# A change to a kernel

A Trainium2 kernel in raw Bass. Each change is traced through the code before it is run; then its result is given, and at the end why.

## The inputs

From the reference program:

~~~python
D_MODEL = 1024
BATCH = 1
SEQ = 256
DEPTH = 1
DEC_BATCH = 8
DEC_SEQ = 16
PAST_LEN = 256
CHUNK = 64
Q_BLOCK = 128
N_MEM = 256
H_MLA = 8
Q_LORA = 256
KV_LORA = 128
NOPE_DIM = 64
ROPE_DIM = 32
V_DIM = 64
ROPE_THETA = 10000.0
MLA_SCALE = (NOPE_DIM + ROPE_DIM) ** -0.5
H_FOX = 8
HD_FOX = 64
FOX_SCALE = HD_FOX ** -0.5
FORGET_BIAS_INIT = 3.0
H_MEM = 4
HD_MEM = 128
MEM_SCALE = HD_MEM ** -0.5
N_BRANCH = 3
N_EXPERTS = 64
TOP_K = 8
N_GROUPS = 8
TOPK_GROUPS = 4
D_EXPERT = 256
D_SHARED = 256
ROUTED_SCALE = 2.5
ALPHA = (2 * DEPTH) ** 0.25
BETA = (8 * DEPTH) ** -0.25
NORM_EPS = 1e-5
NEG_INF = -1e30
IN_WIDTHS = (Q_LORA, KV_LORA, ROPE_DIM, H_FOX * HD_FOX, H_FOX * HD_FOX, H_FOX * HD_FOX, H_FOX,
             H_MEM * HD_MEM, N_BRANCH * D_MODEL)
D_IN = sum(IN_WIDTHS)
kernel_name = "hybrid_mla_fox_memory_moe_stream_step"
~~~

The reference program's inputs, by name, type and shape:

~~~text
x_prompt: float32 [1, 256, 1024]
x_sample: float32 [8, 16, 1024]
mem_prompt: float32 [1, 256, 1024]
cache_mla_latent: float32 [1, 8, 256, 128]
cache_mla_krope: float32 [1, 8, 256, 32]
cache_fox_k: float32 [1, 8, 256, 8, 64]
cache_fox_v: float32 [1, 8, 256, 8, 64]
cache_fox_logf: float32 [1, 8, 256, 8]
cache_mem_k: float32 [1, 8, 256, 4, 128]
cache_mem_v: float32 [1, 8, 256, 4, 128]
ln1_g: float32 [1, 1024]
ln1_b: float32 [1, 1024]
w_in: float32 [1, 1024, 5544]
b_f: float32 [1, 8]
q_norm_g: float32 [1, 256]
w_q_up: float32 [1, 256, 768]
kv_norm_g: float32 [1, 128]
w_kv_up: float32 [1, 128, 1024]
w_mem_k: float32 [1, 1024, 512]
w_mem_v: float32 [1, 1024, 512]
w_br_mla: float32 [1, 512, 1024]
w_br_fox: float32 [1, 512, 1024]
w_br_mem: float32 [1, 512, 1024]
w_out: float32 [1, 1024, 1024]
ln2_g: float32 [1, 1024]
ln2_b: float32 [1, 1024]
w_router: float32 [1, 1024, 64]
router_bias: float32 [1, 64]
w_e_gate: float32 [1, 64, 1024, 256]
w_e_up: float32 [1, 64, 1024, 256]
w_e_down: float32 [1, 64, 256, 1024]
w_s_gate: float32 [1, 1024, 256]
w_s_up: float32 [1, 1024, 256]
w_s_down: float32 [1, 256, 1024]
~~~

## The kernel

This version passes the check below. Parts that the changes do not touch are left out, as marked.

~~~python
from contextlib import ExitStack
import numpy as np
import concourse.bass as bass
from concourse import mybir
F32 = mybir.dt.float32
I32 = mybir.dt.int32
ALU = mybir.AluOpType
ACT = mybir.ActivationFunctionType
AX = mybir.AxisListType.X
P = 128
D = 1024
KD = D // P
SEQ, NB, NQ, PAST, NMEM = 256, 8, 16, 256, 256
TT = 3
T = TT * P
H, HM = 8, 4
QL, KVL, RD, ND = 256, 128, 32, 64
CHUNK = 64
E, TOPK, NG, TG = 64, 8, 8, 4
FE = 256
CAP = 64
PAIRS = E // 2
CHUNK_CAP = 32
MORE = 92
FIXED = PAIRS + 1
LAST = PAIRS + MORE // 4
EARLY = PAIRS // 2 - 2
COLS = E + MORE + 16
# ... lines 29 to 49 left out
def constants():
# ... lines 51 to 76 left out
    half = RD // 2
    inv = np.float32(10000.0) ** (-np.arange(half, dtype=np.float32) / np.float32(half))
    pos = np.concatenate([np.arange(SEQ), PAST + np.arange(P) % NQ]).astype(np.float32)
# ... lines 80 to 127 left out
def plan():
# ... lines 129 to 137 left out
        for half in range(2):
# ... lines 139 to 204 left out
        for half in range(2):
            s.append(("T", "y", j, half))
    for j in range(TT):
# ... lines 208 to 231 stand in the diff
    U = units()
    PLAN = plan()
    WU = w_units()
    NW = 4
    pos_in = {}
    count = {"P": 0, "S": 0, "T": 0, "V": 0}
    for st in PLAN:
        if st[0] in count:
            pos_in[st] = count[st[0]]
            count[st[0]] += 1
    def done_at(*st):
        return pos_in[st] + 1
# ... lines 244 to 258 left out
    first_of = {"lat": 0, "fk": 2, "fv": 4, "fq": 6, "mq": 8, "mk": 10, "mv": 12, "g": 14, "br": 26, "out": 32, "s_gate": 36, "s_up": 37, "s_down": 38}
    with ExitStack() as ctx:
        def region(name, cols):
            return ctx.enter_context(nc.sbuf_tensor(name, [P, cols], F32))
        def sem(name):
            return ctx.enter_context(nc.semaphore(name))
# ... lines 265 to 267 left out
            def take(self, *shape):
                n = int(np.prod(shape))
                v = self.reg[:, self.at:self.at + n]
                self.at += n
                assert self.at <= self.cols, (self.at, self.cols)
                if len(shape) == 2:
                    v = v.rearrange("p (a b) -> p a b", b=shape[1])
                if len(shape) == 3:
                    v = v.rearrange("p (a b c) -> p a b c", b=shape[1], c=shape[2])
                return v
# ... lines 278 to 281 left out
        xT = region("xT", 3072)[:, :].rearrange("p (k t) -> p k t", k=KD)
        R_O = region("branch_out", o_cols)
        R_Y = region("merge", y_cols)
        R_W = region("weight_ring", w_cols)
        R_A = region("arena", a_cols)
        R_M = region("small", m_cols)
        idx = ctx.enter_context(nc.sbuf_tensor("idx", [P, 8], I32))
        table = ctx.enter_context(nc.sbuf_tensor("table", [1, 96], I32))
        def cc(name, rows=P):
            o, w = CST[name]
            return cst[0:rows, o:o + w]
# ... lines 293 to 345 left out
        M = Space(R_M, m_cols)
# ... lines 347 to 354 left out
        rt = M.take(3, 128)
# ... lines 356 to 373 left out
        N = Space(R_Y, y_cols)
        w_rt = N.take(KD, E)
        rb_b = N.take(E)
        sc, sel, masked, rep, mask, tmp3 = (N.take(TT, E) for _ in range(6))
        g8 = N.take(24, 8)
        gs, gm = N.take(24), N.take(24)
        TGP = R_W[:, 6144:6144 + TT * COLS * 3].rearrange("p (j x) -> p j x", j=TT)
        tgp = TGP.rearrange("p j (e c) -> p j e c", c=3)
        t8 = N.take(TT, TOPK)
        wsum = N.take(TT)
        counts, chunks, first, more_n = (N.take(1) for _ in range(4))
        over = N.take(10)
        offs = N.take(MORE)
        since, is_in, begun, shift = (N.take(MORE) for _ in range(4))
        pcol = [N.take(TT, 12) for _ in range(2)]
        info = N.take(LAST + 4, 2)
        now_info = N.take(2, 2)
        fresh = N.take(2)
        empty = N.take(1)
        XO = Space(R_O, o_cols)
        onehot = [XO.take(TT, 2, CAP) for _ in range(2)]
        after_onehot = XO.at
        xgT = [XO.take(KD, P) for _ in range(2)]
# ... lines 397 to 399 left out
        back = [XO.take(T) for _ in range(2)]
        xg = [R_M[:, mark_fr:mark_fr + D], R_W[:, 2 * D:3 * D]]
        yo = [R_W[:, i * D:(i + 1) * D] for i in range(2)]
# ... lines 403 to 408 stand in the diff
        ew_down = [v[:, 4096:6144].rearrange("p (m n) -> p m n", m=2) for v in ew]
        sh_gate, sh_upw = (R_W[:, i * 2048:(i + 1) * 2048].rearrange("p (k f) -> p k f", k=KD) for i in range(2))
# ... lines 411 to 413 left out
        ps = {r: [ctx.enter_context(nc.psum_tensor(f"ps_{r}{i}", [P, 512], F32)) for i in range(2)] for r in "PSTV"}
        done = {r: sem(f"{r}_done") for r in "PSTV"}
        free = {r: sem(f"{r}_free") for r in "PSTV"}
# ... lines 417 to 448 left out
        router_loaded = sem("router_loaded")
# ... lines 450 to 455 left out
        mask_ready = sem("mask_ready")
        count_ready = sem("count_ready")
        flag_ready = sem("flag_ready")
# ... lines 459 to 463 left out
        slots_done = sem("slots_done")
        idx_ready = sem("idx_ready")
        info_ready = sem("info_ready")
        back_ready = sem("back_ready")
# ... lines 468 to 470 left out
        xg_cleared = sem("xg_cleared")
# ... lines 472 to 480 left out
        yo_ready = sem("yo_ready")
        summed = sem("summed")
        added = sem("added")
        gathers_started = sem("gathers_started")
        now_copied = sem("now_copied")
# ... lines 486 to 491 stand in the diff
        last_added = sem("last_added")
        more_step = sem("more_step")
# ... lines 494 to 502 left out
        def if_more(eng):
            eng.wait_ge(flag_ready, 1)
# ... lines 505 to 508 left out
        tiles = [ps["V"][0], ps["V"][1], ps["S"][1]]
        block = ctx.enter_context(nc.Block())
        def w_load(eng, n):
            name, k0, c0, w = WU[n] if len(WU[n]) == 4 else WU[n] + (0, 0, 0)
            if n >= NW:
                ring = last_use[n - NW][0]
                eng.wait_ge(done[ring], done_at(*last_use[n - NW]))
# ... lines 516 to 526 left out
        def _(sp):
# ... lines 528 to 622 left out
            sp.wait_ge(done["P"], done_at("P", "sh", 3))
# ... lines 624 to 627 left out
            sp.wait_ge(flag_ready, 1)
# ... lines 629 to 647 left out
        def _(pool):
# ... lines 649 to 653 left out
            pool.wait_ge(free["P"], done_at("P", "fk", 2))
            store_pair(pool, "fox_k", fk_tok)
            pool.wait_ge(free["P"], done_at("P", "fv", 2))
            store_pair(pool, "fox_v", fv_tok)
            pool.wait_ge(free["P"], done_at("P", "mk", 1))
            pool.dma_start(flat_out("p_mem_k", 2), mk_tok).then_inc(stored, 16)
# ... lines 660 to 671 stand in the diff
                if not isinstance(n, int) or n >= 2:
                    pool.wait_ge(xg_turned, 2 * n - 2)
# ... lines 674 to 681 stand in the diff
            for n in range(2 * EARLY + 3, FIXED):
                gather(n, n % 2)
            pool.wait_ge(xg_loaded[0], 16 * (FIXED // 2 + 1))
# ... lines 685 to 694 left out
        def _(pe):
            mm = nc.tensor.matmul
            def bank(st):
                n = pos_in[st]
                if n >= 2:
                    pe.wait_ge(free[st[0]], n - 1)
                return ps[st[0]][n % 2]
            def w_wait(n):
                s = n % NW
                per = [32 if WU[m][0] == "lat" else 16 for m in range(n + 1) if m % NW == s]
                pe.wait_ge(w_loaded[s], sum(per))
                return wring[:, s]
            def tr(out, in_, n):
                return nc.tensor.transpose(out, in_, ident[0:n, 0:n])
            def tok_major(st, first, src, j, w):
                out = bank(st)
                for k in range(KD):
                    if k % 4 == 0:
                        slot = w_wait(first + k // 4)
                    last = mm(out[:, 0:w], src[:, k, j * P:(j + 1) * P], slot[:, k % 4, 0:w], start=(k == 0), stop=(k == KD - 1))
                last.then_inc(done["P"], 1)
            def feat_major(st, first, m):
                out = bank(st)
                for k in range(KD):
                    if k % 4 == 0:
                        slot = w_wait(first + k // 4)
# ... lines 721 to 791 left out
            def gate_products(n, k0):
                st = ("P", "g", n)
                out = bank(st) if k0 == 0 else ps["P"][pos_in[st] % 2]
                slot = w_wait(first_of["g"] + (n // TT) * 2 + k0 // 4)
# ... lines 796 to 798 left out
                if k0 == KD - 2:
                    last.then_inc(done["P"], 1)
            def slot_tokens(n, par, quad=False):
                w = 12 if quad else 6
                pe.wait_ge(onehot_built, n + 1)
                for j in range(TT):
# ... lines 805 to 821 stand in the diff
                if ring == "T":
                    if key[0] == "x":
                        _, j, half = key
                        pe.wait_ge(x_loaded[j], 16)
                        out = bank(st)
# ... lines 827 to 909 left out
                elif ring == "P":
                    if key[0] == "lat":
                        pe.wait_ge(free["T"], done_at("T", "x", key[1], 1))
# ... lines 913 to 915 left out
                    elif key[0] in ("mk", "mv"):
                        pe.wait_ge(free["T"], done_at("T", "mem", 1, 1))
# ... lines 918 to 920 left out
                    elif key[0] == "qr":
                        j = key[1]
                        pe.wait_ge(free["T"], done_at("T", "lat", j))
                        pe.wait_ge(up_loaded, 32)
                        out = bank(st)
                        for k in range(2):
                            wv = w_q[:, k, :].rearrange("p (h c) -> p h c", h=H)[:, :, ND:ND + RD]
# ... lines 928 to 935 left out
                    elif key[0] == "qa":
                        h = key[1]
                        pe.wait_ge(free["P"], done_at("P", "qn", h))
                        pe.wait_ge(free["T"], done_at("T", "uk", 1))
                        out = bank(st)
                        mm(out[:, 0:T], wukT[0:64, h, :], qn_up[0:64, h % 2, :], start=True, stop=True).then_inc(done["P"], 1)
# ... lines 942 to 955 stand in the diff
                    n = key[0]
# ... lines 957 to 967 stand in the diff
                        if key[1] == "p":
                            pe.wait_ge(cst_loaded, 16)
                            pe.wait_ge(logf_ready, 1)
                            mm(out[0:40, 0:256], LFn[:, 0, :], cst[:, CST["tri"][0]:CST["tri"][0] + 256], start=True, stop=False)
                            last = mm(out[0:40, P:256], LFn[:, 1, :], cc("tri"), start=False, stop=True)
# ... lines 973 to 981 left out
                    elif key[0] == "ov":
                        kind, g, i, q, rows, keys = U[key[1]]
                        pe.wait_ge(free["V"], done_at("V", "o", key[1]))
# ... lines 985 to 994 left out
                    elif key[0] == "b":
                        _, br, cb, j = key
                        pe.wait_ge(free["T"], done_at("T", "o", len(U) - 1))
                        slot = w_wait(first_of["br"] + br * 2 + cb)
# ... lines 999 to 1002 left out
                    elif key[0] == "out":
                        _, j, half = key
                        pe.wait_ge(free["T"], done_at("T", "y", j, 1))
                        out = bank(st)
                        for k in range(KD):
                            if k % 4 == 0:
# ... lines 1009 to 1029 stand in the diff
                        w_wait(first_of["s_down"])
                        out = bank(st)
                        for m in range(2):
# ... lines 1033 to 1035 left out
            def turn(n, q, count):
                pe.wait_ge(xg_loaded[q], 16 * count)
# ... lines 1038 to 1042 left out
                        last = nc.tensor.transpose(ps["T"][half][:, k * P:(k + 1) * P], xv[:, half * 4 + k, :], ident)
                    last.then_inc(xg_turned, 1)
            def step(n, q, loaded, quad=False, turned=None, listed=False, lists=None):
                pe.wait_ge(xgT_ready, 2 * n + 2)
                for sems, w, bank, finished in ((gate_loaded, ew_gate, ps["P"][0], gate_done), (up_loaded2, ew_up, ps["P"][1], up_done)):
# ... lines 1048 to 1056 left out
                pe.wait_ge(idx_ready, n + 3 if lists is None else lists)
                for m in range(2):
                    last = nc.tensor.transpose(ps["S"][0][:, m * P:(m + 1) * P], hid.rearrange("c (f m) -> c m f", m=2)[:, m, :], ident)
                last.then_inc(hid_turned, 1)
                pe.wait_ge(yo_ready, 2 * n + 2)
                pe.wait_ge(back_ready, n + 1)
# ... lines 1063 to 1072 left out
                for half in range(2):
                    pe.wait_ge(added, 6 * n + 10 + half)
                    for m in range(2):
                        for r, wide, h in strips(q, quad):
# ... lines 1077 to 1086 stand in the diff
            for n in range(2 * EARLY, PAIRS):
                step(n, n % 2, [(n % 2, 32 * (n // 2 + 1))], turned=(n + 1) // 2 + 1, listed=n + 3 < FIXED, lists=min(n + 3, FIXED))
            step(PAIRS, 0, [(0, 32 * (PAIRS // 2 + 1)), (1, 32 * (PAIRS // 2 + 1))], quad=True, lists=FIXED)
            with if_more(pe):
                for n in range(FIXED, FIXED + 2):
                    slot_tokens(n, n % 2, True)
# ... lines 1093 to 1105 left out
        def _(act):
            chain = [0]
            def link(ins):
                chain[0] += 1
                ins.then_inc(act_step, 1)
                act.wait_ge(act_step, chain[0])
# ... lines 1112 to 1122 left out
            for st in PLAN:
                ring, key = st[0], st[1:]
                if ring == "P":
# ... lines 1126 to 1166 left out
                    last.then_inc(free["P"], 1)
# ... lines 1168 to 1172 left out
                elif ring == "V" and key[0] == "b":
                    n = (key[1] * 2 + key[2]) * TT + key[3]
                    if n == 0:
                        store_gates()
                        act.wait_ge(gates_stored, 16 * 6 * TT)
                        act.wait_ge(free["V"], done_at("V", "o", len(U) - 1))
                        for m in range(2):
                            act.dma_start(egate[m], gates_dram[m]).then_inc(gates_loaded[m], 16)
                    if n + 2 < 6 * TT:
                        act.wait_ge(free["V"], done_at(*st))
# ... lines 1183 to 1191 left out
                elif ring == "S":
# ... lines 1193 to 1197 left out
                    fn(prob[n % 3][0:rows, 0:nk * P], ps["S"][n % 2][0:rows, 0:nk * P], ACT.Exp, bias=mx[0:rows, n:n + 1],
                       accum_out=sm[0:rows, n:n + 1]).then_inc(exp_ready, 1)
                    store_gates()
                elif ring == "ln1stats":
                    j = key[0]
# ... lines 1203 to 1209 stand in the diff
                act.wait_ge(gate_done, n + 1)
                fn(sil, ps["P"][0][:, 0:256], ACT.Silu).then_inc(silu_ready, 1)
                act.wait_ge(back_ready, n + 2)
                for half in range(2):
                    act.wait_ge(down_done, 2 * n + half + 1)
                    fn(yo[q][:, half * 512:(half + 1) * 512], ps["V"][half][:, :], ACT.Copy, scale=now_info[:, q, 1:2])\
                        .then_inc(yo_ready, 1)
# ... lines 1217 to 1221 left out
            act.wait_ge(yo_ready, 2 * FIXED + 2)
            with if_more(act):
# ... lines 1224 to 1226 left out
                act.wait_ge(yo_ready, 2 * LAST + 2)
# ... lines 1228 to 1233 left out
        def _(dve):
# ... lines 1235 to 1237 left out
            def link(ins):
                steps[now[0]] += 1
                ins.then_inc(now[0], 1)
                dve.wait_ge(now[0], steps[now[0]])
# ... lines 1242 to 1250 left out
            def prep(n):
# ... lines 1252 to 1255 left out
                if n >= 3:
                    dve.wait_ge(done["S"], n - 2)
                if kind == "fox" and (g == "s" or q == 0):
                    dve.wait_ge(free["V"], done_at("V", "c", g))
                if kind == "fox" and g == "p" and q == 0:
                    link(V.tensor_scalar(LH[i % 2], FX, cc("oh")[:, i:i + 1], None, ALU.mult))
                if g == "s" and kind == "fox":
                    ts = slice(256 + NQ * i, 256 + NQ * (i + 1))
# ... lines 1264 to 1269 left out
                if g == "s" and kind == "mem":
                    ts = slice(256 + NQ * i, 256 + NQ * (i + 1))
                    link(V.tensor_copy(qbd_mem[:, :, 0:NQ], mqT[:, :, ts]))
                dve.sem_inc(prep_ready, 1)
            def norm_stats(j):
# ... lines 1275 to 1277 left out
                V.bn_aggr(rt[:, 0, 2 * j:2 * j + 2], st6).then_inc(lnv_ready, 1)
            def norm_apply(j, base, ready):
                dve.wait_ge(rstd1_ready, base + j + 1)
                xv = x_sb[:, j, :]
# ... lines 1282 to 1288 stand in the diff
                link(V.tensor_tensor(sel, sc, rb_b.unsqueeze(1).to_broadcast([P, TT, E]), ALU.add))
                for j in range(TT):
                    for g in range(NG):
                        ins = V.max(g8[:, j * NG + g, :], sel[:, j, g * 8:(g + 1) * 8])
                link(ins)
                link(V.tensor_tensor(gs, g8[:, :, 0], g8[:, :, 1], ALU.add))
# ... lines 1295 to 1298 left out
                for j in range(TT):
                    V.tensor_tensor(more[j], gk[j], gi[j], ALU.is_gt)
                    ins = V.tensor_tensor(same[j], gk[j], gi[j], ALU.is_equal)
                link(ins)
                link(V.tensor_tensor(rep, rep, cc("before").unsqueeze(1).to_broadcast([P, TT, E]), ALU.mult))
                link(V.tensor_tensor(masked, masked, rep, ALU.add))
                for j in range(TT):
                    ins = V.tensor_reduce(gm[:, j * 8:(j + 1) * 8], more[j], AX, ALU.add)
# ... lines 1307 to 1310 left out
                for j in range(TT):
                    ins = V.tensor_tensor(grouped[j], sel[:, j, :].rearrange("p (g c) -> p g c", g=8), keep[j], ALU.mult)
                link(ins)
                link(V.tensor_scalar(gm, gm, 1.0, 1e30, ALU.subtract, ALU.mult))
                for j in range(TT):
                    ins = V.tensor_tensor(grouped[j], grouped[j], keep[j], ALU.add)
                link(ins)
                for j in range(TT):
                    ins = V.max(t8[:, j, :], masked[:, j, :])
                link(ins)
                for j in range(TT):
                    ins = V.match_replace(rep[:, j, :], t8[:, j, :], masked[:, j, :], -3e38)
                link(ins)
                V.tensor_tensor(mask, rep, masked, ALU.not_equal).then_inc(mask_ready, 1)
                dve.wait_ge(mask_ready, 1)
                link(V.tensor_tensor(rep, sc, mask, ALU.mult))
                link(V.tensor_reduce(wsum, rep, AX, ALU.add))
                link(V.reciprocal(wsum, wsum))
                for j in range(TT):
                    V.tensor_scalar(tgp[:, j, 0:E, 1], rep[:, j, :], wsum[:, j:j + 1], 2.5, ALU.mult, ALU.mult)
                    ins = V.tensor_scalar(tgp[:, j, 0:E, 0], mask[:, j, :], 0.0, cc("tok")[:, j:j + 1], ALU.mult, ALU.add)
# ... lines 1332 to 1356 stand in the diff
                    e = dve.value_load(table[0:1, i:i + 1], min_val=0, max_val=E - 1)
                    ins = V.tensor_copy(tgp[:, :, E + i:E + i + 1, :].rearrange("p j o c -> p j (o c)"),
                                        tgp[:, :, bass.ds(e, 1), :].rearrange("p j o c -> p j (o c)"))
                link(ins)
                at = tgp[:, :, E + lo:E + hi, 2]
                link(V.tensor_tensor(at, at, offs[:, lo:hi].unsqueeze(1).to_broadcast([P, TT, hi - lo]), ALU.subtract))
            def build_onehot(n, par, quad=False):
                strips_n, wide = (4, CHUNK_CAP) if quad else (2, CAP)
                first_col = E + (n - PAIRS) * 4 if quad else 2 * n
                V.tensor_copy(pcol[par][:, :, 0:3 * strips_n], tgp[:, :, bass.ds(first_col, strips_n), :].rearrange("p j h c -> p j (h c)"))\
                    .then_inc(column_copied, 1)
                dve.wait_ge(column_copied, n + 1)
                iota = cc("iota")[:, 0:wide].unsqueeze(1).to_broadcast([P, strips_n, wide])
                for j in range(TT):
                    pos = pcol[par][:, j, 0:3 * strips_n].rearrange("p (h c) -> p h c", c=3)[:, :, 2:3].to_broadcast([P, strips_n, wide])
                    oh = onehot[par][:, j].rearrange("p h c -> p (h c)").rearrange("p (h c) -> p h c", c=wide)
# ... lines 1373 to 1379 stand in the diff
                    V.tensor_copy(fresh[r:r + wide, 1:2], out[r:r + wide, 3 * h + 1:3 * h + 2])
                dve.wait_ge(empty_found, n + 1)
                V.scalar_tensor_tensor(fresh[:, 0:1], out[:, 0:1], -1.0, empty, ALU.add, ALU.add).then_inc(info_ready, 1)
                dve.wait_ge(info_ready, n + 1)
                V.tensor_copy(idx[:, par:par + 1], fresh[:, 0:1]).then_inc(idx_ready, 1)
                V.tensor_copy(info[:, bass.ds(n, 1), :].rearrange("p o c -> p (o c)"), fresh)
            for st in PLAN:
                ring, key = st[0], st[1:]
                if ring == "T":
                    dve.wait_ge(done["T"], done_at(*st))
                    src = ps["T"][pos_in[st] % 2]
                    src4 = src[:, :].rearrange("p (k t) -> p k t", k=4)
                    if key[0] in ("x", "mem", "y", "x1"):
                        dst = {"x": xT, "mem": memT, "y": yT, "x1": xT}[key[0]]
# ... lines 1394 to 1397 left out
                    elif key[0] == "lat":
                        ts = slice(key[1] * P, (key[1] + 1) * P)
# ... lines 1400 to 1414 left out
                    elif key[0] == "clat":
                        b = key[1]
                        n = next(i for i, u in enumerate(U) if u[:3] == ("mla", "s", b))
                        dve.wait_ge(done["S"], n - 2)
                        V.tensor_copy(latTc.rearrange("p (t c) -> p t c", t=2), src4[:, 0:2, :])
                        last = V.tensor_copy(krTc[0:RD].rearrange("p (t c) -> p t c", t=2), src4[0:RD, 2:4, :])
                    elif key[0] in ("cfk", "cmk"):
# ... lines 1422 to 1424 left out
                        dve.wait_ge(done["S"], n - 2)
                        dst = fkTc if key[0] == "cfk" else mkTc
                        last = V.tensor_copy(dst[:, :, t * P:(t + 1) * P], src4)
                    elif key[0] == "o":
                        kind, g, i, q, rows, keys = U[key[1]]
                        sv = src[:, 0:P].rearrange("p (m c) -> p m c", m=4)
                        ts = slice(256 + NQ * i, 256 + NQ * (i + 1))
# ... lines 1432 to 1452 left out
                elif ring == "rms":
                    dve.wait_ge(free["P"], done_at("P", "lat", 2))
                    dve.wait_ge(vec_loaded, 48)
                    for j in range(TT):
                        link(V.tensor_tensor_reduce(scr, lat_raw[:, j, 0:QL], lat_raw[:, j, 0:QL], 1.0, 0.0,
                                                    ALU.mult, ALU.add, ssq[:, j:j + 1]))
                        ins = V.tensor_tensor_reduce(scr[:, 0:KVL], lat_raw[:, j, QL:QL + KVL], lat_raw[:, j, QL:QL + KVL],
# ... lines 1460 to 1471 left out
                    for j in range(TT):
                        V.scalar_tensor_tensor(qn[:, j, :], lat_raw[:, j, 0:QL], rst[:, j:j + 1], gq_b, ALU.mult, ALU.mult)
                        ins = V.scalar_tensor_tensor(latn[:, j, :], lat_raw[:, j, QL:QL + KVL], rst[:, 3 + j:4 + j], gkv_b,
# ... lines 1475 to 1494 left out
                elif ring == "fades":
# ... lines 1496 to 1498 left out
                    for sign, r in ((-1.0, 0), (1.0, 64)):
                        for tt in range(2):
                            V.tensor_scalar(LFc[:, tt, r:r + 64].rearrange("p (b h) -> p b h", h=H), old[:, tt], sign, None, ALU.mult)
                        ins = V.tensor_scalar(LFs[:, r:r + 64].rearrange("p (b h) -> p b h", h=H), new, sign, None, ALU.mult)
# ... lines 1503 to 1507 left out
                    V.tensor_reduce(mx[0:rows, n:n + 1], ps["S"][n % 2][0:rows, 0:nk * P], AX, ALU.max, negate=True)\
# ... lines 1509 to 1513 left out
                    dve.sem_inc(free["S"], 1)
# ... lines 1515 to 1520 left out
                elif ring == "V":
# ... lines 1522 to 1555 left out
                    elif key[0] == "ov":
# ... lines 1557 to 1560 left out
                        else:
                            ts = slice(256 + NQ * i, 256 + NQ * (i + 1))
                            last = V.tensor_copy(oT[:, 0, :, ts], src[:, 0:64].rearrange("p (m c) -> p m c", m=4))
                    elif key[0] == "b":
# ... lines 1565 to 1569 left out
                        if br:
                            dve.wait_ge(free["V"], done_at("V", "b", br - 1, cb, j))
                        if br == 0:
                            last = V.tensor_tensor(yv, src[:, :], e, ALU.mult)
                        else:
                            link(V.tensor_tensor(e, src[:, :], e, ALU.mult))
                            last = V.tensor_tensor(yv, yv, e, ALU.add)
                    elif key[0] == "out":
# ... lines 1578 to 1587 stand in the diff
                        last = V.tensor_copy(wsum[0:1, 1:2], wsum[0:1, 0:1])
                    elif key[0] == "shd":
                        _, j, half = key
                        dve.wait_ge(x1_stored, 16)
# ... lines 1592 to 1598 stand in the diff
                    dve.wait_ge(free["V"], done_at("V", "out", key[0], 1))
                    norm_stats(key[0])
# ... lines 1601 to 1612 stand in the diff
                    tables()
                elif ring == "shact":
                    dve.wait_ge(free["P"], done_at("P", "sh", 3))
                    V.tensor_tensor(sh_sil, sh_sil, sh_up, ALU.mult).then_inc(hidden_ready, 1)
            def take_turned(n, par):
                for half in range(2):
                    dve.wait_ge(xg_turned, 2 * n + half + 1)
                    V.tensor_copy(xgT[par][:, half * 4:half * 4 + 4, :], ps["T"][half][:, :].rearrange("p (k c) -> p k c", k=4)).then_inc(xgT_ready, 1)
            def pair(n, q, quad=False, turned=True, listed=True, built=True):
                dve.wait_ge(silu_ready, n + 1)
                dve.wait_ge(up_done, n + 1)
                V.tensor_tensor(hid, sil, ps["P"][1][:, 0:256], ALU.mult).then_inc(hid_ready, 1)
# ... lines 1625 to 1627 left out
                V.tensor_copy(hidT.rearrange("p m c -> p (m c)"), ps["S"][0][:, 0:256]).then_inc(hidT_ready, 1)
# ... lines 1629 to 1631 left out
                V.tensor_copy(now_info[:, q, :], info[:, bass.ds(n, 1), :].rearrange("p o c -> p (o c)")).then_inc(now_copied, 1)
                dve.wait_ge(now_copied, n + 1)
                V.tensor_scalar(back[q], tokens, now_info[:, q, 0:1], None, ALU.is_equal).then_inc(back_ready, 1)
                if listed:
                    copy_slots(n + 3, 1 - q, quad or (isinstance(n, int) and n + 3 >= PAIRS))
                if built:
                    if isinstance(n, int) and n + 4 == PAIRS:
                        more_columns(0, 4)
                    build_onehot(n + 4, q, quad or (isinstance(n, int) and n + 4 >= PAIRS))
# ... lines 1641 to 1647 stand in the diff
            copy_slots(2, 0)
            build_onehot(3, 1)
            with dve.Fori(0, EARLY) as i:
# ... lines 1651 to 1655 left out
            dve.wait_ge(back_ready, FIXED + 1)
            with if_more(dve):
# ... lines 1658 to 1670 left out
                dve.wait_ge(back_ready, LAST + 1)
# ... lines 1672 to 1708 left out
~~~

## The check

Each version is built for the chip and then run in the instruction-level simulator with its race detector on. The run must end, and the outputs must be finite and agree with the reference within bounds. A version can fail by a data race, a semaphore race, a deadlock, NaN or inf, wrong values, a read of memory that it has not written, or a refusal by the build. The simulator fills memory that was never written with NaN and refuses most reads of bytes that still belong to an earlier tile.

## Change 1, to the kernel above

~~~diff
--- before.py
+++ after.py
@@ -208,24 +208,18 @@
         s.append(("V", "out", j, 0))
         if j:
             s.append(("ln1apply", j - 1))
+        if j == TT - 1:
+            s += [("T", "x1", 0, 0), ("T", "x1", 0, 1)]
         s.append(("V", "out", j, 1))
         s.append(("ln1stats", j))
-        if j == TT - 1:
-            s += [("T", "x1", 0, 0), ("T", "x1", 0, 1), ("T", "x1", 1, 0), ("T", "x1", 1, 1)]
-    s.append(("ln1apply", TT - 1))
-    s += [("T", "x1", TT - 1, 0), ("T", "x1", TT - 1, 1)]
-    for j in range(TT):
-        s.append(("V", "router", j))
-    for m in range(4):
-        s.append(("P", "sh", m))
-    s.append(("route",))
-    for j in range(TT):
-        s.append(("V", "pos", j))
-    s.append(("tables",))
-    s.append(("first_slots",))
-    s.append(("shact",))
+    s += [("T", "x1", 1, 0), ("T", "x1", 1, 1), ("ln1apply", TT - 1), ("V", "rt", 0), ("shpiece", 0)]
+    s += [("T", "x1", TT - 1, 0), ("T", "x1", TT - 1, 1), ("V", "rt", 1), ("V", "router")]
+    s += [("P", "sh", 0), ("shpiece", 1), ("P", "sh", 1), ("route",), ("V", "pos"), ("shpiece", 2), ("P", "sh", 2)]
+    s += [("tables",), ("slots", 0), ("shpiece", 3), ("slots", 1), ("P", "sh", 3), ("shact",)]
     for j in range(TT):
         for half in range(2):
+            if 2 * j + half < 3:
+                s.append(("chunks", 2 * j + half))
             s.append(("V", "shd", j, half))
     return s
 def build(nc, a, outs):
@@ -403,6 +397,7 @@
         tokens = R_W[:, 3 * D:3 * D + T]
         SH = Space(R_O, o_cols, after_onehot)
         sh_sil, sh_up = SH.take(2, T), SH.take(2, T)
+        rT = SH.take(T)
         ew = [R_A[:, i * 6144:(i + 1) * 6144] for i in range(4)]
         ew_gate = [v[:, 0:2048].rearrange("p (k f) -> p k f", k=KD) for v in ew]
         ew_up = [v[:, 2048:4096].rearrange("p (k f) -> p k f", k=KD) for v in ew]
@@ -486,6 +481,8 @@
         tokens_loaded = sem("tokens_loaded")
         counts_copied = sem("counts_copied")
         chunks_ready = sem("chunks_ready")
+        chunks_done = sem("chunks_done")
+        tgp_cleared = sem("tgp_cleared")
         begun_ready = sem("begun_ready")
         pairs_over = sem("pairs_over")
         last_summed = sem("last_summed")
@@ -660,12 +657,13 @@
             pool.wait_ge(free["P"], done_at("P", "mv", 1))
             pool.dma_start(flat_out("p_mem_v", 2), mv_tok).then_inc(stored, 16)
             pool.wait_ge(stored, 16 * PROJ_STORES)
+            pool.wait_ge(done["V"], done_at("V", "out", TT - 1, 1))
+            nc.gpsimd.memset(TGP, 0.0).then_inc(tgp_cleared, 1)
+            pool.wait_ge(tgp_cleared, 1)
+            nc.gpsimd.memset(tgp[:, :, :, 2], -1.0).then_inc(tgp_cleared, 1)
+            nc.gpsimd.memset(xg[0], 0.0).then_inc(xg_cleared, 1)
+            nc.gpsimd.memset(back[1], 0.0).then_inc(back_ready, 1)
             pool.wait_ge(x1_stored, 16)
-            nc.gpsimd.memset(xg[0], 0.0)
-            nc.gpsimd.memset(back[1], 0.0).then_inc(back_ready, 1)
-            pool.wait_ge(done["P"], done_at("P", "sh", 3))
-            nc.gpsimd.memset(yo[1], 0.0).then_inc(yo_ready, 2)
-            nc.gpsimd.memset(xg[1], 0.0).then_inc(xg_cleared, 1)
             pool.wait_ge(xg_cleared, 1)
             def gather(n, q):
                 pool.wait_ge(idx_ready, n + 1)
@@ -674,8 +672,13 @@
                 pool.sem_inc(gathers_started, 1)
                 pool.indirect_dma_start(xg[q], None, x1_dram, bass.IndirectOffsetOnAxis(ap=idx[:, q:q + 1], axis=0),
                                         bounds_check=T - 1, oob_is_err=False).then_inc(xg_loaded[q], 16)
-            for n in range(3):
-                gather(n, n % 2)
+            gather(0, 0)
+            pool.wait_ge(done["P"], done_at("P", "sh", 3))
+            nc.gpsimd.memset(yo[1], 0.0).then_inc(yo_ready, 2)
+            nc.gpsimd.memset(xg[1], 0.0).then_inc(xg_cleared, 1)
+            pool.wait_ge(xg_cleared, 2)
+            gather(1, 1)
+            gather(2, 0)
             with pool.Fori(0, EARLY) as i:
                 for q in range(2):
                     gather(i * 2 + q + 3, 1 - q)
@@ -805,17 +808,34 @@
                     last = mm(ps["S"][0][:, 0:w], onehot[par][:, j].rearrange("p h c -> p (h c)"), pcol[par][:, j, 0:w],
                               start=(j == 0), stop=(j == TT - 1))
                 last.then_inc(slots_done, 1)
-            def more_chunks():
-                pe.wait_ge(mask_ready, 1)
-                for j in range(TT):
-                    last = mm(ps["S"][1][0:E, 0:1], mask[:, j, :], cc("ones")[:, 0:1], start=(j == 0), stop=(j == TT - 1))
-                last.then_inc(slots_done, 1)
-                pe.wait_ge(chunks_ready, 1)
-                mm(ps["S"][1][0:E, 0:1], cc("strict")[0:E, 0:E], chunks[0:E, :], start=True, stop=True).then_inc(slots_done, 1)
-                pe.wait_ge(begun_ready, 1)
-                mm(ps["S"][1][:, 0:MORE], cc("ones")[0:E, 0:P], shift[0:E, :], start=True, stop=True)
-                mm(ps["S"][0][0:1, 0:MORE], cc("tok")[0:E, 0:1], is_in[0:E, :], start=True, stop=True)
-                mm(ps["S"][0][0:1, MORE:MORE + 1], cc("ones")[0:E, 0:1], chunks[0:E, :], start=True, stop=True).then_inc(slots_done, 1)
+            def more_chunks(k):
+                if k == 0:
+                    pe.wait_ge(mask_ready, 1)
+                    for j in range(TT):
+                        last = mm(ps["S"][1][0:E, 0:1], mask[:, j, :], cc("ones")[:, 0:1], start=(j == 0), stop=(j == TT - 1))
+                    last.then_inc(chunks_done, 1)
+                elif k == 1:
+                    pe.wait_ge(chunks_ready, 1)
+                    mm(ps["S"][1][0:E, 0:1], cc("strict")[0:E, 0:E], chunks[0:E, :], start=True, stop=True).then_inc(chunks_done, 1)
+                else:
+                    pe.wait_ge(begun_ready, 1)
+                    mm(ps["S"][1][:, 0:MORE], cc("ones")[0:E, 0:P], shift[0:E, :], start=True, stop=True)
+                    mm(ps["S"][1][0:1, P:P + MORE], cc("tok")[0:E, 0:1], is_in[0:E, :], start=True, stop=True)
+                    mm(ps["S"][1][0:1, P + MORE:P + MORE + 1], cc("ones")[0:E, 0:1], chunks[0:E, :], start=True, stop=True).then_inc(chunks_done, 1)
+            def shared_products(m, first):
+                st = ("P", "sh", m)
+                out = bank(st) if first else ps["P"][pos_in[st] % 2]
+                if first:
+                    w_wait(first_of["s_gate"] + m // 2)
+                    pe.wait_ge(free["T"], done_at("T", "x1", 1, 1))
+                else:
+                    pe.wait_ge(free["T"], done_at("T", "x1", 2, 1))
+                ts = slice(0, 256) if first else slice(256, T)
+                wv = (sh_gate, sh_upw)[m // 2]
+                for k in range(KD):
+                    last = mm(out[:, ts], wv[:, k, (m % 2) * P:(m % 2 + 1) * P], xT[:, k, ts], start=(k == 0), stop=(k == KD - 1))
+                if not first:
+                    last.then_inc(done["P"], 1)
             pe.wait_ge(ident_loaded, 16)
             for st in PLAN:
                 ring, key = st[0], st[1:]
@@ -942,14 +962,9 @@
                     elif key[0] == "g":
                         gate_products(key[1], KD - 2)
                     elif key[0] == "sh":
-                        m = key[1]
-                        pe.wait_ge(free["T"], done_at("T", "x1", 2, 1))
-                        w_wait(first_of["s_gate"] + m // 2)
-                        out = bank(st)
-                        wv = (sh_gate, sh_upw)[m // 2]
-                        for k in range(KD):
-                            last = mm(out[:, 0:T], wv[:, k, (m % 2) * P:(m % 2 + 1) * P], xT[:, k, :], start=(k == 0), stop=(k == KD - 1))
-                        last.then_inc(done["P"], 1)
+                        shared_products(key[1], False)
+                elif ring == "shpiece":
+                    shared_products(key[0], True)
                 elif ring == "gpiece":
                     gate_products(*key)
                 elif ring == "S":
@@ -957,11 +972,12 @@
                     if n == 0:
                         pe.wait_ge(masks_loaded, 48)
                     scores(n)
-                elif ring == "tables":
-                    more_chunks()
-                elif ring == "first_slots":
-                    for n in range(2):
-                        slot_tokens(n, n)
+                elif ring == "chunks":
+                    more_chunks(key[0])
+                elif ring == "slots":
+                    if key[0]:
+                        pe.wait_ge(idx_ready, key[0])
+                    slot_tokens(key[0], key[0])
                 elif ring == "V":
                     if key[0] == "c":
                         out = bank(st)
@@ -1009,21 +1025,29 @@
                                 slot = w_wait(first_of["out"] + half * 2 + k // 4)
                             last = mm(out[:, :], yT[:, k, j * P:(j + 1) * P], slot[:, k % 4, :], start=(k == 0), stop=(k == KD - 1))
                         last.then_inc(done["V"], 1)
+                    elif key[0] == "rt":
+                        ts = slice(256, T) if key[1] else slice(0, 256)
+                        pe.wait_ge(free["T"], done_at("T", "x1", 1 + key[1], 1))
+                        pe.wait_ge(router_loaded, 32)
+                        out = bank(st)
+                        for k in range(KD // 2):
+                            for h in range(2):
+                                last = mm(out[h * 64:(h + 1) * 64, ts], w_rt[:, h * 4 + k, :], xT[:, h * 4 + k, ts], start=(k == 0), stop=(k == KD // 2 - 1))
+                        last.then_inc(done["V"], 1)
                     elif key[0] == "router":
-                        j = key[1]
-                        pe.wait_ge(free["T"], done_at("T", "x1", 2, 1))
-                        pe.wait_ge(router_loaded, 32)
-                        out = bank(st)
-                        for k in range(KD):
-                            last = mm(out[:, 0:E], xT[:, k, j * P:(j + 1) * P], w_rt[:, k, :], start=(k == 0), stop=(k == KD - 1))
+                        out = bank(st)
+                        for j in range(TT):
+                            pe.wait_ge(free["V"], done_at("V", "rt", j // 2))
+                            last = mm(out[:, j * E:(j + 1) * E], rT[:, j * P:(j + 1) * P], cc("stack"), start=True, stop=True)
                         last.then_inc(done["V"], 1)
                     elif key[0] == "pos":
-                        j = key[1]
                         pe.wait_ge(mask_ready, 1)
                         out = bank(st)
-                        for jj in range(j):
-                            mm(out[:, 0:E], cc("ones")[:, 0:P], mask[:, jj, :], start=(jj == 0), stop=False)
-                        mm(out[:, 0:E], cc("strict"), mask[:, j, :], start=(j == 0), stop=True).then_inc(done["V"], 1)
+                        for j in range(TT):
+                            for jj in range(j):
+                                mm(out[:, j * E:(j + 1) * E], cc("ones")[:, 0:P], mask[:, jj, :], start=(jj == 0), stop=False)
+                            last = mm(out[:, j * E:(j + 1) * E], cc("strict"), mask[:, j, :], start=(j == 0), stop=True)
+                        last.then_inc(done["V"], 1)
                     elif key[0] == "shd":
                         _, j, half = key
                         pe.wait_ge(hidden_ready, 1)
@@ -1077,10 +1101,12 @@
                             last = mm(ps["V"][half][r:r + wide, :], hidT[:, m, r:r + wide],
                                       ew_down[h][:, m, half * 512:(half + 1) * 512], start=(m == 0), stop=(m == 1))
                     last.then_inc(down_done, 1)
-            for ring in "PTV":
-                pe.wait_ge(free[ring], count[ring])
+            pe.wait_ge(free["T"], count["T"])
             turn(0, 0, 1)
+            pe.wait_ge(idx_ready, 2)
             slot_tokens(2, 0)
+            pe.wait_ge(free["P"], count["P"])
+            pe.wait_ge(free["V"], count["V"])
             with pe.Fori(0, EARLY) as i:
                 for q in range(2):
                     step(i * 2 + q, q, [(q, 32 * (i + 1))], turned=i + 1 + q, listed=True)
@@ -1203,7 +1229,7 @@
                     act.wait_ge(lnv_ready, j + 1)
                     link(fn(rst[:, j:j + 1], rt[:, 0, 2 * j + 1:2 * j + 2], ACT.Ln, bias=eps))
                     fn(rst[:, j:j + 1], rst[:, j:j + 1], ACT.Exp, scale=-0.5).then_inc(rstd1_ready, 1)
-                elif st == ("V", "router", 2):
+                elif st == ("V", "router"):
                     act.wait_ge(z_ready, 1)
                     fn(sel, sc, ACT.Exp, scale=-1.0).then_inc(ez_ready, 1)
             def pair(n, q):
@@ -1282,7 +1308,7 @@
                 link(V.scalar_tensor_tensor(xv, xv, rt[:, 0, 2 * j:2 * j + 1], lngb[:, 0:D], ALU.subtract, ALU.mult))
                 V.scalar_tensor_tensor(xv, xv, rst[:, j:j + 1], lngb[:, D:2 * D], ALU.mult, ALU.add).then_inc(ready, 1)
             def route():
-                link(V.memset(TGP, 0.0))
+                dve.wait_ge(tgp_cleared, 2)
                 dve.wait_ge(ez_ready, 1)
                 link(V.tensor_scalar(sel, sel, 1.0, None, ALU.add))
                 link(V.reciprocal(sc, sel))
@@ -1332,25 +1358,24 @@
                 link(ins)
                 link(V.tensor_scalar(tgp[:, :, 0:E, 0], tgp[:, :, 0:E, 0], 1.0, None, ALU.add))
             def tables():
-                dve.wait_ge(free["V"], done_at("V", "pos", TT - 1))
-                link(V.scalar_tensor_tensor(rep, tmp3, 1.0, mask, ALU.add, ALU.mult))
-                link(V.memset(tgp[:, :, :, 2], -1.0))
+                dve.wait_ge(free["V"], done_at("V", "pos"))
                 link(V.tensor_scalar(tgp[:, :, 0:E, 2], rep, -1.0, None, ALU.add))
-            def more_chunks():
-                dve.wait_ge(slots_done, 1)
-                link(V.tensor_copy(counts[0:E], ps["S"][1][0:E, 0:1]))
-                link(V.tensor_scalar(over[0:E], cc("chunks", E), counts[0:E], None, ALU.is_lt))
-                V.tensor_reduce(chunks[0:E], over[0:E], AX, ALU.add).then_inc(chunks_ready, 1)
-                dve.wait_ge(slots_done, 2)
-                link(V.tensor_copy(first[0:E], ps["S"][1][0:E, 0:1]))
-                link(V.tensor_scalar(since[0:E], cc("iota", E), first[0:E], None, ALU.subtract))
-                link(V.tensor_scalar(begun[0:E], since[0:E], 0.0, None, ALU.is_ge))
-                link(V.scalar_tensor_tensor(is_in[0:E], since[0:E], chunks[0:E], begun[0:E], ALU.is_lt, ALU.mult))
-                link(V.tensor_scalar(shift[0:E], since[0:E], float(CHUNK_CAP), float(CAP) - 4096.0, ALU.mult, ALU.add))
-                V.tensor_tensor(shift[0:E], shift[0:E], is_in[0:E], ALU.mult).then_inc(begun_ready, 1)
-                dve.wait_ge(slots_done, 3)
-                V.tensor_copy(table[0:1, 0:MORE + 1], ps["S"][0][0:1, 0:MORE + 1]).then_inc(flag_ready, 1)
-                link(V.tensor_scalar(offs, ps["S"][1][:, 0:MORE], 4096.0, None, ALU.add))
+            def more_chunks(k):
+                dve.wait_ge(chunks_done, k + 1)
+                if k == 0:
+                    link(V.tensor_copy(counts[0:E], ps["S"][1][0:E, 0:1]))
+                    link(V.tensor_scalar(over[0:E], cc("chunks", E), counts[0:E], None, ALU.is_lt))
+                    V.tensor_reduce(chunks[0:E], over[0:E], AX, ALU.add).then_inc(chunks_ready, 1)
+                elif k == 1:
+                    link(V.tensor_copy(first[0:E], ps["S"][1][0:E, 0:1]))
+                    link(V.tensor_scalar(since[0:E], cc("iota", E), first[0:E], None, ALU.subtract))
+                    link(V.tensor_scalar(begun[0:E], since[0:E], 0.0, None, ALU.is_ge))
+                    link(V.scalar_tensor_tensor(is_in[0:E], since[0:E], chunks[0:E], begun[0:E], ALU.is_lt, ALU.mult))
+                    link(V.tensor_scalar(shift[0:E], since[0:E], float(CHUNK_CAP), float(CAP) - 4096.0, ALU.mult, ALU.add))
+                    V.tensor_tensor(shift[0:E], shift[0:E], is_in[0:E], ALU.mult).then_inc(begun_ready, 1)
+                else:
+                    V.tensor_copy(table[0:1, 0:MORE + 1], ps["S"][1][0:1, P:P + MORE + 1]).then_inc(flag_ready, 1)
+                    link(V.tensor_scalar(offs, ps["S"][1][:, 0:MORE], 4096.0, None, ALU.add))
             def more_columns(lo, hi):
                 dve.wait_ge(flag_ready, 1)
                 for i in range(lo, hi):
@@ -1373,7 +1398,7 @@
                     ins = V.tensor_tensor(oh, iota, pos, ALU.is_equal)
                 ins.then_inc(onehot_built, 1)
             def copy_slots(n, par, quad=False):
-                dve.wait_ge(slots_done, n + 4)
+                dve.wait_ge(slots_done, n + 1)
                 out = ps["S"][0]
                 V.tensor_scalar(empty, out[:, 0:1], 0.0, cc("unused"), ALU.is_equal, ALU.mult).then_inc(empty_found, 1)
                 for h, (r, wide, _) in enumerate(strips(0, quad)):
@@ -1578,10 +1603,14 @@
                         _, j, half = key
                         cs = slice(half * 512, (half + 1) * 512)
                         last = V.scalar_tensor_tensor(x_sb[:, j, cs], x_sb[:, j, cs], ALPHA, src[:, :], ALU.mult, ALU.add)
+                    elif key[0] == "rt":
+                        ts = slice(256, T) if key[1] else slice(0, 256)
+                        last = V.tensor_copy(rT[:, ts], src[:, ts])
                     elif key[0] == "router":
-                        last = V.tensor_copy(sc[:, key[1], :], src[:, 0:E])
+                        last = V.tensor_copy(sc.rearrange("p j e -> p (j e)"), src[:, 0:TT * E])
                     elif key[0] == "pos":
-                        last = V.tensor_copy(tmp3[:, key[1], :], src[:, 0:E])
+                        last = V.scalar_tensor_tensor(rep.rearrange("p j e -> p (j e)"), src[:, 0:TT * E], 1.0,
+                                                      mask.rearrange("p j e -> p (j e)"), ALU.add, ALU.mult)
                     elif key[0] == "flag":
                         link(V.tensor_reduce(wsum[0:1, 0:1], src[0:1, 0:P], AX, ALU.max))
                         V.tensor_copy(flag_i[0:1, 0:1], wsum[0:1, 0:1]).then_inc(flag_ready, 1)
@@ -1592,7 +1621,7 @@
                         cs = slice(half * 512, (half + 1) * 512)
                         last = V.scalar_tensor_tensor(x_sb[:, j, cs], x_sb[:, j, cs], ALPHA, src[:, :], ALU.mult, ALU.add)
                     last.then_inc(free["V"], 1)
-                    if key == ("router", 2):
+                    if key == ("router",):
                         dve.wait_ge(free["V"], done_at(*st))
                         dve.sem_inc(z_ready, 1)
                 elif ring == "ln1stats":
@@ -1601,12 +1630,15 @@
                 elif ring == "ln1apply":
                     dve.wait_ge(ln_loaded, 32)
                     norm_apply(key[0], 0, x1_ready)
-                elif ring == "first_slots":
-                    more_chunks()
-                    build_onehot(0, 0)
-                    copy_slots(0, 0)
-                    build_onehot(1, 1)
-                    copy_slots(1, 1)
+                elif ring == "slots":
+                    if key[0] == 0:
+                        build_onehot(0, 0)
+                        build_onehot(1, 1)
+                    copy_slots(key[0], key[0])
+                    if key[0] == 1:
+                        build_onehot(2, 0)
+                elif ring == "chunks":
+                    more_chunks(key[0])
                 elif ring == "route":
                     route()
                 elif ring == "tables":
@@ -1641,7 +1673,6 @@
             def add_tile(k):
                 xv = x_sb[:, k // 2, (k % 2) * 512:(k % 2 + 1) * 512]
                 return V.tensor_tensor(xv, xv, tiles[k % 3][:, :], ALU.add)
-            build_onehot(2, 0)
             dve.sem_inc(added, 6)
             dve.wait_ge(tokens_loaded, 16)
             take_turned(0, 0)
~~~

### Trace

1. Hunks in order.
- Plan: x1 transposes, `rt`, `shpiece`, `slots` and `chunks` reordered; three routers and three `pos` become one each.
- `rT = SH.take(T)`: 384 new columns in R_O.
- New semaphores `chunks_done`, `tgp_cleared`.
- Pool: TGP memsets move here, earlier memsets, `gather(0, 0)` before the `sh 3` wait.
- PE: `more_chunks(k)`, `shared_products`, slots, `rt`, router, pos, tail waits.
- ACT: router key.
- DVE: route, tables, more_chunks, `copy_slots` wait, rt/router/pos drains, slots.

2. Space of `rT`. `onehot` takes 2·3·2·64 = 768 columns, so SH starts at 768. `sh_sil` and `sh_up` take 768 each, to 2304; `rT` is 2304..2688. `xgT` occupies 768..2816 of the same region, so `rT` fits, and lies in `xgT[1]` (1792..2816). Its readers are the router matmuls. `take_turned` writes xgT only after the plan, when the DVE has drained `V router`. No overlap in time. The oT data of the branch products was read before `out`.

3. TGP on Pool. TGP is R_W 6144..7692 (3·172·3 = 1548), inside ring slot 3 (6144..8192). Does any weight still live there? Unit 35 is the last `out` unit (35 % 4 = 3), and units 36, 37, 38 use slots 0, 1, 2. Its last reader is `V out 2 1`, and Pool has `pool.wait_ge(done["V"], done_at("V", "out", TT - 1, 1))`. The second memset overlaps the first; `pool.wait_ge(tgp_cleared, 1)` separates them. `dve.wait_ge(tgp_cleared, 2)` precedes every DVE write of tgp. Tables now writes only columns 0:E of field 2, and the rest is already -1.

4. Other Pool memsets. `back[1]` lies after xgT in R_O, whose branch reader is finished. `xg[0]` is R_M from `mark_fr`; what else used those columns, and whether any is live between `out 2 1` and the x1 store, is in lines left out. `xg_cleared` is 1 before gather 0 and 2 before gather 1. `xg[1]` (slot 1) and `yo[1]` (slot 0) still wait for `sh 3`. `gather(0, 0)` still follows `x1_stored`. Could `yo_ready` ≥ 2 be met by ACT before Pool's inc? ACT's first inc needs `down_done`, which follows PE's own wait for 2. Only Pool can meet it.

5. The x1 transposes inside j = 2. On the DVE: drain out(2,0), ln1apply(1), drain x1(0,0), x1(0,1), drain out(2,1), ln1stats(2). ln1apply(0) stood in j = 1, so x1(0) needs nothing later. ACT's ln1stats(1) precedes ln1apply(1). The transposes overwrite xT, whose projection and gate readers precede the branches. No cycle.

6. `rt`. `out[h * 64:(h + 1) * 64, ts]`: M = 64 with K = 128, column tiles 0 and 64. The two interleaved groups are in quadrants 0-1 and 2-3. The PSUM page of the Trainium skill states that `first_mm` clears the bank over the quadrants the output touches, so neither group loses the other's bits. k runs 0..3 and h adds 4, so all eight chunks are covered. rt 0 waits for x1(1,1) and uses tokens 0:256; rt 1 waits for x1(2,1) and uses 256:384.

7. Router. Output `[:, j*64:(j+1)*64]` from rT's 128 rows and `cc("stack")`. Three complete one-matmul groups share a bank; a start clears bits, not data, so earlier columns stand. Waits `done_at("V", "rt", j // 2)`: j = 0, 1 → rt 0; j = 2 → rt 1. Who defines "stack"? The constants are in lines left out and no hunk adds the name. It must fold rows p and p + 64, and that cannot be confirmed here. The drain writes all of sc; `key == ("router",)` and `st == ("V", "router")` match the new plan entry, so `z_ready` fires once.

8. `pos`. With `bank(st)` at V index n, rt 1 held that bank at n-2 and its drain is awaited. j = 0: strict alone; j = 1: ones·mask0 starts, strict·mask1 adds; j = 2: two ones products, then strict. Each group finishes before the next start clears bits. The DVE reads one PSUM input (src) and one SBUF input (mask): legal. rep was last read in route, which ends in a `link`. Tables waits `free["V"]` before reading rep.

9. Shared products. `shpiece m` writes columns 0:256, `sh m` 256:384 in the same bank with start=True; the first columns are not re-accumulated, so cleared bits do no harm. Only the second increments done P, matching `pos_in`. shpiece 2 calls `bank`, waiting until sh 0 is drained. PE order 0,0,1,1,2,2,3,3 alternates banks; the piece waits x1(1,1), the second x1(2,1). The weight wait is in the first.

10. Slots. DVE: build 0, build 1, copy 0 (slots_done 1), copy 1 (slots_done 2), build 2. PE: slot 0, then `pe.wait_ge(idx_ready, 1)` before S[0] is rewritten; `pe.wait_ge(idx_ready, 2)` before slot 2. idx_ready comes after every read of S[0] in that copy. Build 2 overwrites onehot[0], pcol[0] after slots_done ≥ 1. The three chunk increments moved to `chunks_done`, so `n + 1` replaces `n + 4` exactly. `copy_slots(2, 0)` rewrites idx column 0; `take_turned(0, 0)` before it needs gather 0's data. `fresh` between copies 0 and 1: the write follows the info copy's read on the same strict-FIFO engine, with another operation between.

11. Chunks. All now in S[1], while S[0] belongs to slots. chunks 0 → DVE → `chunks_ready` → chunks 1 → `begun_ready` → chunks 2; each PE rewrite follows a DVE semaphore after the read. chunks 2 writes columns 0:92, 128:220 and 220; table reads 128:221, 93 values. The mask is not altered meanwhile. `offs` is linked before `added` is raised, so `tiles[2]` = S[1] is safe.

12. Tail. `turn(0, 0, 1)` writes the T banks after `free["T"]` is full; gather 0 needs idx_ready 1 and no later PE work. Pool then waits sh 3, already before the turn in PE order. DVE's take_turned follows all shd drains, and PE waits for V only afterwards. No cycle. SP waits for the flag after sh 3; PE's shd needs s_down, loaded in the ring. What SP issues after that flag is partly unseen, but only steps appear to need it.

13. Weighing. No printed line yields a failure. The open points are the contents of "stack" and what lies under `xg[0]`. The riskiest new access is slot 1 rewriting S[0] while copy 0 reads, closed by `pe.wait_ge(idx_ready, key[0])`. The forecast is a pass.

Verdict before the run: it passes the check (chance of passing: 75 in 100).

### Result

The version failed with a data race.

~~~text
RaceCondition: Single-core race (core 0)
WRITE(merge) without proper synchronization with prior op READ(merge) which is DVE instruction #721, but this WRITE is only synchronized with DVE instructions through #720.
Prior Instruction I-7928 : DVE TensorCopy out=[dt.float32@merge_set+2541:[[3072, 128], [1, 2]]] in=[dt.float32@merge_set+2663:[[3072, 128], [1, 2]]] 
Current Instruction I-7931 : DVE TensorCopy out=[dt.float32@merge_set+2664:[[3072, 64], [1, 1]]] in=[dt.float32@ps_S0_set+1:[[512, 64], [1, 1]]] 
~~~

## Trying a fix

The prior instruction, #721, reads two columns at merge+2663: it is the last line of `copy_slots(0, 0)`, which copies `fresh` to `info`. I-7931 writes merge+2664, `fresh[:, 1:2]`, from `ps_S0`+1: the first strip of `copy_slots(1, 1)`. The `info` copy increments nothing, and in between the DVE waits only for `slots_done`, which covers it through #720, the `idx` copy. Before the change `build_onehot(1, 1)` stood between, and its `column_copied` wait also covered #721; the new `slots` branch builds both first. Issue order plus one intervening operation is not the required wait. A repair needs a completed later DVE operation before `fresh` is rewritten. The `empty_found` wait, now after the strips, supplies it when moved before them, for every caller, keeping the new slot order.

~~~diff
--- before.py
+++ after.py
@@ -1402,7 +1402,7 @@
                 out = ps["S"][0]
                 V.tensor_scalar(empty, out[:, 0:1], 0.0, cc("unused"), ALU.is_equal, ALU.mult).then_inc(empty_found, 1)
+                dve.wait_ge(empty_found, n + 1)
                 for h, (r, wide, _) in enumerate(strips(0, quad)):
                     V.tensor_copy(fresh[r:r + wide, 1:2], out[r:r + wide, 3 * h + 1:3 * h + 2])
-                dve.wait_ge(empty_found, n + 1)
                 V.scalar_tensor_tensor(fresh[:, 0:1], out[:, 0:1], -1.0, empty, ALU.add, ALU.add).then_inc(info_ready, 1)
                 dve.wait_ge(info_ready, n + 1)
~~~

The operation that increments `empty_found` is issued after the previous `info` copy, so waiting for it before the strips orders both columns of `fresh` behind that read, as `column_copied` did before. No count changes, and the later `info_ready` wait still covers the strips and the final write. The other calls already have a build between them. The remaining risk is a second fault in the chunks, the shared products or the tail, which this run had not reached. Chance of passing: 77 in 100.

The patched version passed the check.

The pass, in the simulator and not on a chip, confirms that waiting for `empty_found` before the strips orders the rewrite of `fresh`. It cures the fault and keeps the new slot order. The strips no longer overlap the `empty` operation, in any caller. "A repair needs a completed later DVE operation" is too strong: a wait on the `info` copy itself would do. "The other calls already have a build between them" rests partly on left-out lines. "Which this run had not reached" is wrong for most of the shared products: in PE order all of them but `sh` 3 stand before `slots` 1, whose copy was already running.

## Why change 1 failed

The deciding rule comes from the message: queue order alone does not synchronise two DVE instructions for this check.

On a chip harm looks unlikely: the engine takes its instructions in order, the DRAIN picture on the Trainium skill's VectorE page puts the last input's consumption before the next start, and another operation lies between. The same page says a next operation that is not held starts earlier, so this is not settled. Not run on a chip.

The trace in hindsight. Step 10 went wrong. It reached the exact pair and closed it with "the write follows the info copy's read on the same strict-FIFO engine, with another operation between". That assumed queue order counts as synchronisation for the race detector. The code argues otherwise: dependent DVE operations are separated by `link`, which increments a semaphore and waits on it, and `copy_slots` itself waits on `info_ready` and `empty_found` between its own operations.

Asking which semaphore wait covers the info copy, and whether it comes before the next write of `fresh`, would have shown the gap.

Step 13's "No printed line yields a failure" was therefore false, and it named the wrong riskiest access: the S[0] reuse is closed by `idx_ready`, while `fresh` was not. The copies of slots 1 and 2 stay separated by `build_onehot(2, 0)`. The trace named no second fault, and the patched version met none.

To carry over. When calls on the DVE are reordered, check what semaphore wait the moved call supplied between two uses of a shared scratch buffer, and that a later wait or an explicit drain covers the last reader rather than the instruction before it; for this race detector, queue order on the DVE is not enough.
